# A change to a kernel

A Trainium2 kernel in Tile. Each change is traced through the code before it is run; then its result is given, and at the end why.

## The inputs

From the reference program:

~~~python
D_MODEL = 1024
BATCH = 1
SEQ = 512
DEPTH = 2
CTX_LEN = 256
GRID_W = 64
HEAD_DIM = 64
D_MIX = D_MODEL
N_GROUPS = 4
GROUP_W = D_MIX // N_GROUPS
EPS = 1e-6
ROPE_BASE = 10000.0
SWA_HEADS = GROUP_W // HEAD_DIM
SWA_KV_HEADS = SWA_HEADS // 2
SWA_WINDOW = 128
SWA_BLOCK = 128
SWA_Q = SWA_HEADS * HEAD_DIM
SWA_KV = SWA_KV_HEADS * HEAD_DIM
SWA_COLS = SWA_Q + 2 * SWA_KV
RET_HEADS = GROUP_W // HEAD_DIM
RET_W = RET_HEADS * HEAD_DIM
RET_CHUNK = 128
RET_EPS = 1e-5
RET_COLS = 4 * RET_W
RWKV_HEADS = GROUP_W // HEAD_DIM
RWKV_W = RWKV_HEADS * HEAD_DIM
RWKV_DECAY_LORA = 64
RWKV_A_LORA = 64
RWKV_GATE_LORA = 128
RWKV_EPS = 64e-5
RWKV_COLS = 3 * RWKV_W + RWKV_DECAY_LORA + RWKV_A_LORA + RWKV_GATE_LORA
MLA_HEADS = GROUP_W // HEAD_DIM
MLA_Q_LORA = 256
MLA_KV_LORA = 128
MLA_NOPE = 64
MLA_ROPE = 32
MLA_V = HEAD_DIM
MLA_QK = MLA_NOPE + MLA_ROPE
MLA_BLOCK = 128
MLA_COLS = MLA_Q_LORA + MLA_KV_LORA + MLA_ROPE
N_IN = SWA_COLS + RET_COLS + RWKV_COLS + MLA_COLS
~~~

The reference program's inputs, by name, type and shape:

~~~text
x: float32 [1, 512, 1024]
c: float32 [1, 1024]
ctx: float32 [1, 256, 1024]
c_ctx: float32 [1024]
ada_w: float32 [2, 1024, 6144]
ada_b: float32 [2, 6144]
pre_mix_g: float32 [2, 1024]
post_mix_g: float32 [2, 1024]
pre_mlp_g: float32 [2, 1024]
post_mlp_g: float32 [2, 1024]
w_in: float32 [2, 1024, 2976]
w_out: float32 [2, 1024, 1024]
swa_sink: float32 [2, 4]
ret_gn_g: float32 [2, 256]
rwkv_mu: float32 [2, 1024]
rwkv_w0: float32 [2, 2, 256]
rwkv_w_up: float32 [2, 2, 64, 256]
rwkv_a0: float32 [2, 2, 256]
rwkv_a_up: float32 [2, 2, 64, 256]
rwkv_g_up: float32 [2, 128, 256]
rwkv_kk: float32 [2, 256]
rwkv_ka: float32 [2, 256]
rwkv_rk: float32 [2, 4, 64]
rwkv_gn_g: float32 [2, 256]
mla_q_norm_g: float32 [2, 256]
mla_w_uq: float32 [2, 256, 384]
mla_kv_norm_g: float32 [2, 128]
mla_w_ukv: float32 [2, 128, 512]
mlp_w1: float32 [2, 1024, 4096]
mlp_w2: float32 [2, 4096, 1024]
~~~

## The kernel

This version passes the check below. Parts that the changes do not touch are left out, as marked.

~~~python
from contextlib import ExitStack
from itertools import chain
import numpy as np
import concourse.bass as bass
import concourse.tile as tile
from concourse import mybir
F32 = mybir.dt.float32
F32R = mybir.dt.float32r
BF16 = mybir.dt.bfloat16
AF = mybir.ActivationFunctionType
ALU = mybir.AluOpType
AX = mybir.AxisListType
PSUM = bass.MemoryType.PSUM
DRAM = bass.MemoryType.DRAM
DM = 1024
TC, TL, T = 256, 512, 768
EPS = 1e-6
C_DEC = float(np.exp(-0.5))
MLA_SCALE = 96.0 ** -0.5
CTX = (0, 256)
LAT = (256, 512)
SWA_Q, SWA_K, SWA_V = 0, 2, 3
RET_Q, RET_K, RET_V, RET_G = 4, 6, 8, 10
RW_R, RW_K, RW_V, RW_WD, RW_GD = 12, 14, 16, 18, 19
ML_Q, ML_KV = 20, 22
PRM = [("pre_mix_g", 8), ("pre_mlp_g", 8), ("ret_gn_g", 2), ("rwkv_mu", 8), ("rwkv_a0", 4), ("rwkv_kk", 2),
       ("rwkv_ka", 2), ("rwkv_rk", 2), ("rwkv_gn_g", 2), ("mla_q_norm_g", 2), ("mla_kv_norm_g", 1)]
def const_arrays():
    f = np.float32
    p = np.arange(128)
    same = (p[:, None] // 64) == (p[None, :] // 64)
# ... lines 32 to 42 left out
    L = 1
# ... lines 44 to 46 left out
        up, dn = blk & lo_s & ~lo_t, blk & ~lo_s & lo_t
# ... lines 48 to 65 left out
    def rope(n_tok, d_rot):
        d_ax = d_rot // 2
        inv = (f(10000.0) ** (-np.arange(0, d_ax, 2, dtype=f) / f(d_ax))).astype(f)
        tok = np.arange(n_tok)
        pos = np.stack([tok // 64, tok % 64], 0).astype(f)
        d = np.arange(d_rot)
        ax, half, fr = d // d_ax, (d // (d_ax // 2)) % 2, d % (d_ax // 2)
        ang = (pos[ax] * inv[fr][:, None]).astype(f)
        return np.cos(ang).astype(f), (np.sin(ang) * np.where(half == 0, -1, 1)[:, None]).astype(f)
# ... lines 75 to 89 left out
    return off, {"c_cst": cst, "c_ropea": np.ascontiguousarray(ropea), "c_roped": np.ascontiguousarray(roped),
                 "c_ret": np.ascontiguousarray(ret.reshape(2, 128, 512).astype(f)), "c_mask": np.ascontiguousarray(mk.astype(ml_dtypes.bfloat16))}
def merge(*streams):
    live = [[g, 0.0, float(tot)] for g, tot in streams]
    while live:
        z = min(live, key=lambda z: z[1] / z[2])
        try:
            z[1] += next(z[0])
        except StopIteration:
            live.remove(z)
def side_by_side(*gens):
    live = list(gens)
    while live:
        for g in list(live):
            try:
                yield next(g)
            except StopIteration:
                live.remove(g)
def run_all(g):
    for _ in g:
        pass
class Block:
    ND, NB = 17, 16
    def __init__(self, tc, I, O, coff, dbg=None):
        self.tc, self.nc, self.I, self.O, self.coff = tc, tc.nc, I, O, coff
        self.flip = 0
        self.uid = 0
    def mm(self, ps, lhsT, rhs, start, stop):
        self.nc.tensor.matmul(ps, lhsT, rhs, start=start, stop=stop)
    def tp(self, ps, x, ident):
        self.nc.tensor.matmul(ps, x, ident, start=True, stop=True, is_transpose=True)
    def rebank(self, one, two):
        self.pairs, self.free_banks = one, {1: list(range(one)), 2: list(two)}
    def pr(self, n=512):
        b = self.free_banks[1].pop(0)
        return self.ps[:, 512 * b:512 * b + n]
    def pb(self):
        b = self.free_banks[2].pop(0)
        return self.ps[:, 512 * b:512 * b + 1024]
    def ptok(self):
        return self.pb()[:, 256:1024]
    def done(self, ps):
        b = ps.offset % 4096 // 512
        if b < self.pairs:
            self.free_banks[1].append(b)
        else:
            self.free_banks[2].append(b - b % 2)
    def D(self, name, dt=F32):
        return self.mp.tile([128, 2, T], dt, tag="D", name=name, bufs=self.ND)
    def B(self, name, dt=F32):
        return self.mp.tile([128, 1024], dt, tag="B", name=name, bufs=self.NB)
    def W(self, name, n=1024):
        return self.mp.tile([128, n], F32, tag="wr", name=name, bufs=2)
    def row(self, name):
        return self.D(name).rearrange("p h x -> p (h x)")[:, 0:1024]
    def cc(self, name, rows=slice(0, 128)):
        o, n = self.coff[name]
        return self.cst[rows, o:o + n]
    def split(self, hi, lo, src, lo_eng=None):
        self.nc.scalar.copy(hi, src)
        (lo_eng or self.nc.vector).tensor_tensor(lo, src, hi.bitcast(F32), ALU.subtract)
    def lo_engine(self):
        self.flip += 1
        return self.nc.gpsimd if self.flip % 3 == 0 else self.nc.vector
    def rsqrt_small(self, ss, n, eps):
        nc = self.nc
        k = ss.shape[1]
        r = self.mp.tile([128, k], F32, tag="rs", name="rs", bufs=4)
        nc.gpsimd.tensor_scalar(r, ss, 1.0 / n, eps, ALU.mult, ALU.add)
        nc.gpsimd.tensor_tensor(r, r, self.mhalf[:, 0:1].broadcast_to([128, k]), ALU.pow)
        return r
    def head_rstd(self, blocks, tiles, mul, add, add_op, dst):
        nc, mp = self.nc, self.mp
        nb = len(blocks)
        ps = self.pr(12 * nb)
# ... lines 165 to 168 left out
        r = mp.tile([128, 24], F32, tag="hr", name="hr", bufs=2)[:, :12 * nb]
# ... lines 170 to 179 left out
        rr = mp.tile([24, 128], F32, tag="hrr", name="hrr", bufs=1)[0:12 * nb]
# ... lines 181 to 183 left out
        dd = self.dr.tile([nb, 2, T], F32, name=f"rstd{self.uid}")
        nc.sync.dma_start(dd.rearrange("q r (t x) -> (q r t) x", x=128), rr)
        for p in range(nb):
            for j in range(2):
                nc.sync.dma_start(dst[p][64 * j:64 * j + 64, 128 * t0:T], dd[p, j, 128 * t0:].partition_broadcast(64))
    def run(self):
        tc = self.tc
        with ExitStack() as es:
            en = es.enter_context
            self.cp = en(tc.tile_pool(name="const", bufs=1))
            self.mp = en(tc.tile_pool(name="main", bufs=1))
            self.ps = en(tc.tile_pool(name="psum", bufs=1, space=PSUM)).tile([128, 4096], F32, name="ps")
            self.rebank(4, (4, 6))
            self.dr = en(tc.tile_pool(name="dram", bufs=1, space=DRAM))
# ... lines 198 to 203 left out
    def start(self):
        nc, I = self.nc, self.I
        self.cst = self.cp.tile([128, I["c_cst"].shape[1]], F32, name="cst")
        nc.sync.dma_start(self.cst[:, 0:128], I["c_cst"][:, 0:128])
        rows = self.cp.tile([16, 128], F32, tag="rows", name="crows", bufs=2)
        nc.sync.dma_start(rows[0:8], I["c"].rearrange("o (k p) -> (o k) p", p=128))
        nc.sync.dma_start(rows[8:16], I["c_ctx"].rearrange("(k p) -> k p", p=128))
        self.mhalf = self.cp.tile([128, 1], F32, name="mhalf")
        nc.vector.memset(self.mhalf, -0.5)
        ps = self.pr(16)
        self.tp(ps, rows, self.cc("ident", slice(0, 16))[:, :16])
        th = self.cp.tile([128, 16], F32, name="cth")
        cs = self.cp.tile([128, 16], F32, name="ccs")
        nc.vector.tensor_copy(cs, ps)
        self.done(ps)
        nc.scalar.activation(th, cs, AF.Tanh, scale=0.5)
        nc.vector.tensor_scalar(th, th, 0.5, 0.5, ALU.mult, ALU.add)
        self.sil = self.cp.tile([128, 8, 32], F32, name="sil")
        nc.vector.memset(self.sil, 0.0)
        nc.vector.tensor_tensor(self.sil[:, :, 0:2].rearrange("p k s -> p s k"),
                                cs.rearrange("p (s k) -> p s k", s=2), th.rearrange("p (s k) -> p s k", s=2), ALU.mult)
        self.mod = [self.dr.tile([2, 6 * DM], F32, name=f"mod{l}") for l in range(2)]
        self.xs = [self.dr.tile([T, DM], F32, name=f"xs{i}") for i in range(3)]
        self.late = None
        xh = {}
        def rows(tl):
            for t in tl:
                xh[t] = self.row("x")
                nc.sync.dma_start(xh[t], self.x_src(0, t))
                self.x_norm(xh[t], xh[t], self.row("sq"))
        steps = self.ada(0, 0, "B", True)
        for k in range(4):
            next(steps)
        rows([2, 3, 4, 5])
        self.prm = [self.params(0)]
        ps = self.last_step(steps)
        nc.sync.dma_start(self.cst[:, 128:], I["c_cst"][:, 128:])
        rows([0, 1])
        mod = self.modulation(0, "pre_mix_g", ps.rearrange("p (q g e) -> p e g q", q=4, e=32)[:, 0:2])
        self.done(ps)
        self.hT = [self.D("hT", F32R) for _ in range(8)]
        self.make_hT(self.hT, xh, mod, [2, 3, 4, 5], self.row("v"))
        self.late = lambda: self.make_hT(self.hT, xh, mod, [0, 1], self.row("v"))
        self.prm.append(self.params(1))
        self.msk = self.cp.tile([128, 3, 128], BF16, name="msk")
        nc.sync.dma_start(self.msk, I["c_mask"])
    def last_step(self, g):
        while True:
            try:
                next(g)
            except StopIteration as e:
                return e.value
    def params(self, l):
        nc, I = self.nc, self.I
        n = sum(c for _, c in PRM)
        rows = self.cp.tile([n, 128], F32, tag="rows", name="prow", bufs=2)
        nc.sync.dma_start(rows, I["prm"][l])
        ps = self.pr(n)
        self.tp(ps, rows, self.cc("ident", slice(0, n))[:, :n])
        t = self.cp.tile([128, n], F32, name=f"prm{l}")
        nc.vector.tensor_copy(t, ps)
# ... lines 265 to 269 left out
        ex = self.cp.tile([128, 26], F32, name=f"prx{l}")
# ... lines 271 to 278 left out
        sk = self.cp.tile([128, 8], F32, name=f"sink{l}")
        nc.sync.dma_start(sk[:, 0:4], I["swa_sink"][l].partition_broadcast(128))
        nc.vector.tensor_scalar(sk[:, 4:8], sk[:, 0:4], -1.0, None, ALU.mult)
        d["sink"], d["nsink"] = sk[:, 0:4], sk[:, 4:8]
        return d
    def ada(self, l, part, tag, stay=False):
        nc, I = self.nc, self.I
        c0 = part * 2048
        ps = self.pr()
        bias = None
        def load_bias():
            bias = self.W("abias")[:, 0:512]
            for g in range(4):
                nc.sync.dma_start(bias[32 * g:32 * g + 32], I["ada_b"][l, c0 + 512 * g:c0 + 512 * g + 512].partition_broadcast(32))
            return bias
        if stay:
            bias = load_bias()
        for k in range(8):
            for h in range(2):
                w = self.B("adaw") if tag == "B" else self.W("adaw")
                nc.sync.dma_start(w, I["ada_w"][l, 128 * k:128 * k + 128, c0 + 1024 * h:c0 + 1024 * h + 1024])
                for j in range(2):
                    g = 2 * h + j
                    self.mm(ps[32 * g:32 * g + 32, :], self.sil[:, k, :], w[:, 512 * j:512 * j + 512], k == 0, k == 7)
            yield 1000
        if bias is None:
            bias = load_bias()
        nc.vector.tensor_tensor(bias, ps, bias, ALU.add)
        self.done(ps)
        if not stay:
            for g in range(4):
                nc.sync.dma_start(self.mod[l][:, c0 + 512 * g:c0 + 512 * g + 512], bias[32 * g:32 * g + 2, :])
            return
        ps = self.pr()
        for q in range(4):
            self.tp(ps[:, 128 * q:128 * q + 128], bias[:, 128 * q:128 * q + 128], self.cc("ident"))
        return ps
    def modulation(self, l, gname, src):
        nc = self.nc
        m = self.cp.tile([128, 32], F32, tag="modc", name="modc", bufs=1)
        nc.vector.tensor_copy(m.rearrange("p (s g q) -> p s g q", s=2, g=4), src)
        A = self.cp.tile([128, 2, 8], F32, tag="modA", name="modA", bufs=1)
        m4 = m.rearrange("p (s w k) -> p s w k", s=2, w=2)
        for s in range(2):
            nc.vector.scalar_tensor_tensor(A[:, s], m4[:, s, 1], 1.0, self.prm[l][gname], ALU.add, ALU.mult)
        return A, m4
    def mod_channels(self, l, which):
        nc = self.nc
        off, gname = ((0, "pre_mix_g") if which == 0 else (3072, "pre_mlp_g"))
        rows = self.cp.tile([32, 128], F32, tag="rows", name="mrows", bufs=2)
        for s in range(2):
            nc.sync.dma_start(rows[16 * s:16 * s + 16], self.mod[l][s, off:off + 2048].rearrange("(j p) -> j p", p=128))
        ps = self.pr(32)
        self.tp(ps, rows, self.cc("ident", slice(0, 32))[:, :32])
        mod = self.modulation(l, gname, ps.rearrange("p (s g q) -> p s g q", s=2, g=4))
        self.done(ps)
        return mod
    def x_norm(self, x, xhat, sq):
        nc = self.nc
        ss = self.mp.tile([128, 1], F32, tag="ss", name="ss", bufs=4)
        nc.scalar.activation(sq, x, AF.Square, accum_out=ss)
        r = self.rsqrt_small(ss, DM, EPS)
        nc.vector.tensor_scalar(xhat, x, r[:, 0:1], None, ALU.mult)
    def make_hT(self, hT, xh, mod, tl, room):
        nc = self.nc
        A, m4 = mod
        s, n, t0 = (1 if tl[0] < 2 else 0), 128 * len(tl), 128 * tl[0]
        cs = slice(t0, t0 + n)
        for k in range(8):
            ps = self.pr(n)
            for t in tl:
                self.tp(ps[:, 128 * t - t0:128 * t - t0 + 128], xh[t][:, 128 * k:128 * k + 128], self.cc("ident"))
            o = n * k % 1024
            v = room[:, o:o + n]
            nc.scalar.activation(v, ps, AF.Identity, bias=m4[:, s, 0, k:k + 1], scale=A[:, s, k:k + 1])
            self.done(ps)
            hi, lo = hT[k][:, 0, cs], hT[k][:, 1, cs]
            nc.vector.tensor_copy(hi, v)
            self.lo_engine().tensor_tensor(lo, v, hi.bitcast(F32), ALU.subtract)
    def load_w(self, src, shape, pool=None):
        nc = self.nc
        raw = self.mp.tile(shape, F32, tag="wr", name="wraw", bufs=2)
        nc.sync.dma_start(raw, src)
        if pool == "B":
            hi, lo = self.B("whi", F32R), self.B("wlo", F32R)
        else:
            hi = self.mp.tile(shape, F32R, tag="wh", name="whi", bufs=2)
            lo = self.mp.tile(shape, F32R, tag="wl", name="wlo", bufs=2)
        self.split(hi, lo, raw, self.lo_engine())
        return hi, lo
    def w_in(self, l, b):
        return self.load_w(self.I["w_in_b"][l, b], [128, 8, 128])
    def proj(self, ps, wh, wl, hT, segs):
        for t0, n in segs:
            s = slice(t0, t0 + n)
            for k in range(8):
                self.mm(ps[:, s], wh[:, k, :], hT[k][:, 0, s], k == 0, False)
                self.mm(ps[:, s], wh[:, k, :], hT[k][:, 1, s], False, False)
                self.mm(ps[:, s], wl[:, k, :], hT[k][:, 0, s], False, k == 7)
                if k % 2:
                    yield 2.5 * n
    def mixers(self, l, emit):
        self.rebank(4, (4, 6))
        self.sp = {}
        for nm, n in (("swa", 4), ("mla", 3), ("ret", 8)):
            self.sp[nm] = self.dr.tile([n, 128, T], F32, name=f"sp_{nm}{l}")
        self.sp["kpe"] = self.dr.tile([32, T], F32, name=f"sp_kpe{l}")
# ... lines 386 to 388 left out
        streams = [(self.rw.recur(), 200.0), (self.in_spilled(l, self.hT, emit), 115e3 if emit else 97e3)]
# ... lines 390 to 392 left out
    def in_spilled(self, l, hT, emit):
# ... lines 394 to 396 left out
        def stage():
            if st[1] == 0:
                st[0] = self.D("st")
            st[1] = 1 - st[1]
            return st[0][:, 1 - st[1]]
        def block(b, dst, full, scale):
            wh, wl = self.w_in(l, b)
            ps = self.ptok()
            segs = [LAT, CTX] if full or emit else [LAT]
            a = 0 if len(segs) == 2 else 256
            yield from self.proj(ps, wh, wl, hT, segs)
            o = stage()
            nc.scalar.activation(o[:, a:], ps[:, a:], AF.Copy, scale=scale)
            self.done(ps)
            nc.sync.dma_start(dst[:, a:], o[:, a:])
        yield from block(ML_Q, s["mla"][0], False, 1.0)
        yield from block(ML_Q + 1, s["mla"][1], False, 1.0)
        yield from block(ML_KV, s["mla"][2], True, 1.0)
        raw = self.mp.tile([128, 8, 32], F32, tag="wr", name="wraw", bufs=2)
        nc.sync.dma_start(raw, self.I["w_kpe"][l])
        w = self.mp.tile([128, 8, 64], F32R, tag="wh", name="whi", bufs=2)
        self.split(w[:, :, 0:32], w[:, :, 32:64], raw)
        ps = self.ptok()[0:64]
        for t0, n in (LAT, CTX):
            for k in range(8):
                for i in range(2):
                    self.mm(ps[:, t0:t0 + n], w[:, k, :], hT[k][:, i, t0:t0 + n], k == 0 and i == 0, k == 7 and i == 1)
                if k % 2:
                    yield 2.0 * n
# ... lines 426 to 430 left out
        for g in range(2):
            yield from block(SWA_Q + g, s["swa"][g], False, 0.125)
        yield from block(SWA_K, s["swa"][2], True, 1.0)
        yield from block(SWA_V, s["swa"][3], True, 1.0)
        for b in range(2):
            yield from block(RET_Q + b, s["ret"][b], False, 1.0)
            yield from block(RET_K + b, s["ret"][2 + b], True, 0.125)
            yield from block(RET_G + b, s["ret"][4 + b], False, 1.0)
            yield from block(RET_V + b, s["ret"][6 + b], True, 1.0)
    def attention(self, l, emit):
        merge((self.rw.tail(), 8.0), (self.mla_prep(l, emit), 16e3), (self.swa_prep(l, emit), 4e3))
        self.rebank(2, (2, 4, 6))
        rest = chain(self.rw.finish(), self.ret(l, emit), self.w_out(l, 0))
        streams = [(self.mla(l, emit), 58e3 if emit else 48e3), (self.swa(l, emit), 45e3 if emit else 38e3),
                   (rest, 40e3 if emit else 34e3)]
        if l == 0:
            streams.append((chain(*[self.ada(1, p, "W") for p in range(3)]), 24e3))
        merge(*streams)
    def ypair(self, key):
        self.y[key] = self.D("y", F32R)
        return self.y[key][:, 0], self.y[key][:, 1]
    def softmax(self, ps, n, nsink, sink, scale):
        nc, mp = self.nc, self.mp
        nm = mp.tile([128, 4], F32, tag="nm", name="nm", bufs=6)
        nc.vector.tensor_reduce(nm[:, 0:1], ps[:, :n], axis=AX.X, op=ALU.max, negate=True)
        if nsink is not None:
            nc.vector.tensor_tensor(nm[:, 0:1], nm[:, 0:1], nsink, ALU.min)
        else:
            nc.vector.tensor_tensor(nm[:, 0:1], nm[:, 0:1], scale, ALU.mult)
        p = self.B("prob")
        nc.scalar.activation(p[:, :n], ps[:, :n], AF.Exp, bias=nm[:, 0:1], scale=1.0 if scale is None else scale,
                             accum_out=nm[:, 1:2])
        self.done(ps)
        if nsink is not None:
            nc.scalar.activation(nm[:, 2:3], nm[:, 0:1], AF.Exp, bias=sink)
            nc.vector.tensor_tensor(nm[:, 1:2], nm[:, 1:2], nm[:, 2:3], ALU.add)
        nc.vector.reciprocal(nm[:, 3:4], nm[:, 1:2])
        nc.vector.tensor_scalar(p[:, :n], p[:, :n], nm[:, 3:4], None, ALU.mult)
        return p
    def transposed(self, p, n):
        pt = self.B("pt")
        nb = n // 128
        cuts = [0, nb] if nb <= 4 else [0, nb // 2, nb]
        for a, b in zip(cuts, cuts[1:]):
            ps = self.pr()
            for j in range(a, b):
                self.tp(ps[:, 128 * (j - a):128 * (j - a) + 128], p[:, 128 * j:128 * j + 128], self.cc("ident"))
# ... lines 478 to 483 left out
    def token_major(self, dst, x, how="ident"):
        ps = self.ptok()
        for t in range(6):
            if how == "ident":
                self.tp(ps[:, 128 * t:128 * t + 128], x[:, 128 * t:128 * t + 128], self.cc("ident"))
            else:
                self.mm(ps[:, 128 * t:128 * t + 128], x[:, 128 * t:128 * t + 128], self.cc(how), True, True)
        self.nc.scalar.copy(dst, ps)
        self.done(ps)
        return dst.rearrange("p (t c) -> p t c", t=6)
    def put_y(self, yh, yl, t0, n, ps):
        self.nc.scalar.copy(yh[:, t0:t0 + n], ps)
        self.nc.vector.tensor_tensor(yl[:, t0:t0 + n], ps, yh[:, t0:t0 + n].bitcast(F32), ALU.subtract)
# ... lines 497 to 511 left out
    def mla_prep(self, l, emit):
        nc, I = self.nc, self.I
# ... lines 514 to 519 left out
        C, S = rt[:, 0, 0:512], rt[:, 1, 0:512]
# ... lines 521 to 528 left out
        rq = self.cp.tile([128, 12], F32, tag="rq", name="rq", bufs=1)
# ... lines 530 to 550 left out
        rr = self.cp.tile([6, 128], F32, tag="rrow", name="rrow", bufs=1)
        nc.vector.tensor_copy(rr, pt[0:6])
        self.done(pt)
        dd = self.dr.tile([T], F32, name=f"rkv{l}")
        nc.sync.dma_start(dd.rearrange("(t x) -> t x", x=128), rr)
        nc.sync.dma_start(rk, dd.partition_broadcast(128))
        def rotate(x, r):
            ps = self.pr(512)
            self.mm(ps[r], self.cc("permd", r)[:, r], x[r, 256:], True, True)
            nc.vector.tensor_tensor(tmp[r], ps[r], S[r], ALU.mult)
            self.done(ps)
            nc.gpsimd.tensor_tensor(x[r, 256:], x[r, 256:], C[r], ALU.mult)
            nc.vector.tensor_tensor(x[r, 256:], x[r, 256:], tmp[r], ALU.add)
        def up_q(b):
            ps = self.ptok()
            for t0, n in segs:
                for k in range(2):
                    self.mm(ps[:, t0:t0 + n], wuq[:, k, 128 * b:128 * b + 128], qd[:, k, t0:t0 + n], k == 0, k == 1)
            return ps
# ... lines 570 to 573 left out
        ps = up_q(2)
# ... lines 575 to 606 left out
    def mla(self, l, emit):
        q, k, v, rq = self.mq, self.mk, self.mv, self.mrq
        def scores(key, j):
            hp, t = key
            h, nk = 2 * hp + j, 256 if t < 2 else 768
            ps = self.ptok()
            for c0, n in ([CTX] if t < 2 else [CTX, LAT]):
                self.mm(ps[:, c0:c0 + n], q[h][0:96, 128 * t:128 * t + 128], k[h][0:96, c0:c0 + n], True, True)
            return self.softmax(ps, nk, None, None, rq[:, t:t + 1]), nk
        def values(key, pts, nk):
            hp, t = key
            if ("mla", hp) not in self.y:
                self.ypair(("mla", hp))
            y = self.y["mla", hp]
            po = self.pr(128)
            for kb in range(nk // 128):
                for j in range(2):
                    self.mm(po[64 * j:64 * j + 64, :], v[:, kb, 64 * (2 * hp + j):64 * (2 * hp + j) + 64],
                            pts[j][:, kb, :], kb == 0, kb == nk // 128 - 1)
            self.put_y(y[:, 0], y[:, 1], 128 * t, 128, po)
            self.done(po)
        units = [((hp, t), j) for hp in range(2) for t in (range(6) if emit else range(2, 6)) for j in range(2)]
        return self.attend(units, scores, values)
    def swa_prep(self, l, emit):
        nc, I, s = self.nc, self.I, self.sp
# ... lines 632 to 651 left out
    def swa(self, l, emit):
        d = self.prm[l]
        qq, k, v = self.swt
        blocks = lambda t: [0, 1] + ([b for b in (t - 1, t, t + 1) if 2 <= b < 6] if t >= 2 else [])
        def scores(key, j):
            g, t = key
            kb = blocks(t)
            n = 128 * len(kb)
            r = slice(64 * j, 64 * j + 64)
            ps = self.ptok()
            qs = qq[r, g, 128 * t:128 * t + 128]
            self.mm(ps[:, 0:256], qs, k[r, 0:256], True, True)
            if t >= 2:
                self.mm(ps[:, 256:n], qs, k[r, 128 * kb[2]:128 * kb[-1] + 128], True, False)
                ms = [(i, 1 if b == t - 1 else 2) for i, b in enumerate(kb) if b >= 2 and b != t]
                for m, (i, w) in enumerate(ms):
                    self.mm(ps[:, 128 * i:128 * i + 128], self.msk[:, 0, :], self.msk[:, w, :], False, m == len(ms) - 1)
            h = 2 * j + g
            return self.softmax(ps, n, d["nsink"][:, h:h + 1], d["sink"][:, h:h + 1], None), n
        def values(key, pts, n):
            g, t = key
            kb = blocks(t)
            if ("swa", g) not in self.y:
                self.ypair(("swa", g))
            y = self.y["swa", g]
            po = self.pr(128)
            for i, b in enumerate(kb):
                for j in range(2):
                    self.mm(po[64 * j:64 * j + 64, :], v[:, b, 64 * j:64 * j + 64], pts[j][:, i, :], i == 0, i == len(kb) - 1)
            self.put_y(y[:, 0], y[:, 1], 128 * t, 128, po)
            self.done(po)
        units = [((g, t), j) for g in range(2) for t in (range(6) if emit else range(2, 6)) for j in range(2)]
        return self.attend(units, scores, values)
    def ret(self, l, emit):
        nc, I = self.nc, self.I
# ... lines 687 to 693 left out
        for hp in range(2):
# ... lines 695 to 727 left out
            S, U = cjx(self.B("rS")[:, 0:T]), cjx(pu)
# ... lines 729 to 737 left out
            P = []
# ... lines 739 to 771 left out
    def gate_row(self, l, s, off, gname):
        nc = self.nc
        g, t = self.row("gate"), self.row("gain")
        nc.sync.dma_start(g, self.mod[l][s, off:off + 1024].partition_broadcast(128))
        nc.sync.dma_start(t, self.I[gname][l].partition_broadcast(128))
        nc.gpsimd.tensor_tensor(g, g, t, ALU.mult)
        return g
    def closing(self, l, which, src, dst, mod, hT, room):
        nc = self.nc
        gates = {c: self.gate_row(l, c, *which) for c in range(2 if l == 0 else 1)}
        prev, pairs, xh = [], [], {}
        row1 = lambda: self.mp.tile([128, 1], F32, tag="ss", name="ss", bufs=4)
        def finish_rows():
            t, y, x, sq, ss, free = prev.pop()
            r = self.rsqrt_small(ss, DM, EPS)
            nc.vector.scalar_tensor_tensor(sq, y, r[:, 0:1], gates[int(t < 2)], ALU.mult, ALU.mult)
            if free:
                self.done(y)
            nc.vector.tensor_tensor(x, x, sq, ALU.add)
            nc.sync.dma_start(dst(t), x)
            if hT is None:
                return lambda: None
            s2 = row1()
            nc.scalar.activation(sq, x, AF.Square, accum_out=s2)
            def scale():
                r2 = self.rsqrt_small(s2, DM, EPS)
                nc.vector.tensor_scalar(sq, x, r2[:, 0:1], None, ALU.mult)
                xh[t] = sq
                if t % 2:
                    pairs.append([t - 1, t])
            return scale
        def step(t, y=None, add=None, free=False):
            if pairs:
                self.make_hT(hT, xh, mod, pairs.pop(), room())
            scale = finish_rows() if prev else (lambda: None)
            if t is None:
                scale()
                if pairs:
                    self.late = lambda: self.make_hT(hT, xh, mod, pairs.pop(), room())
                return
            x, sq, ss = self.row("x"), self.row("sq"), row1()
            nc.sync.dma_start(x, src(t))
            if add is not None:
                nc.vector.tensor_tensor(y, y, add, ALU.add)
                self.done(add)
            nc.scalar.activation(sq, y, AF.Square, accum_out=ss)
            scale()
            prev.append((t, y, x, sq, ss, free))
        return step
    def x_src(self, l, t):
        if l == 0:
            return self.I["ctx"][0, 128 * t:128 * t + 128] if t < 2 else self.I["x"][0, 128 * (t - 2):128 * (t - 1)]
        return self.xs[1][128 * t:128 * t + 128]
    ORDER = [("mla", 0), ("mla", 1), ("swa", 0), ("swa", 1), ("ret", 0), ("ret", 1), ("rwkv", 0), ("rwkv", 1)]
    def w_out(self, l, half):
        if half == 0:
            self.wo = {}
        for j in range(8):
            raw = self.W("wraw")[:, 0:512]
            self.nc.sync.dma_start(raw, self.I["w_out_k"][l, j][:, 512 * half:512 * half + 512])
            w = self.B("wo", F32R).rearrange("p (h c) -> p h c", h=2)
            self.split(w[:, 0], w[:, 1], raw, self.lo_engine())
            self.wo[half, j] = w
            yield 500
    def out(self, l, emit):
        nc = self.nc
        tiles = [2, 3, 4, 5] + ([0, 1] if emit else [])
        run_all(self.w_out(l, 1))
        mod = self.mod_channels(l, 1)
        self.hT = [self.y[key] for key in self.ORDER]
        yp = {}
        def half(t, nh):
            if t not in yp:
                yp[t] = self.pb()
            ps = yp[t][:, 512 * nh:512 * nh + 512]
            ts_ = slice(128 * t, 128 * t + 128)
            for j, key in enumerate(self.ORDER):
                y, w = self.y[key], self.wo[nh, j]
                self.mm(ps, y[:, 0, ts_], w[:, 0], j == 0, False)
                self.mm(ps, y[:, 0, ts_], w[:, 1], False, False)
                self.mm(ps, y[:, 1, ts_], w[:, 0], False, j == 7)
        tile_of = lambda d: lambda t: d[128 * t:128 * t + 128]
        step = self.closing(l, (2048, "post_mix_g"), lambda t: self.x_src(l, t), tile_of(self.xs[2 * l]), mod, self.hT,
                            lambda: self.row("v"))
        half(tiles[0], 0)
        half(tiles[1], 0)
        for t in tiles:
            if t != tiles[0] and t != tiles[1]:
                half(t, 0)
            half(t, 1)
            step(t, yp[t], free=True)
        step(None)
    def mlp(self, l, emit):
        nc, I = self.nc, self.I
        tiles = [2, 3, 4, 5] + ([0, 1] if emit else [])
        hT = self.hT
        ya = {}
        a0 = 0 if emit else 256
        NS = 8
        def up(sc, down_sc):
            f, wd = [], []
            segs = [LAT] if sc else [(256, 256), (512, 256)]
            segs = segs + [CTX] if emit else segs
            ahead = {}
            if self.late:
                for b in range(2):
                    ahead[b] = *self.load_w(I["w1_b"][l, b], [128, 8, 128]), self.ptok()
                    run_all(self.proj(ahead[b][2], *ahead[b][:2], hT, segs[:len(segs) - 1]))
                self.late()
                self.late = None
            for b in range(4):
                if sc < NS and b not in ahead:
                    wh, wl = self.load_w(I["w1_b"][l, 4 * sc + b], [128, 8, 128])
                if down_sc >= 0:
                    r0 = 512 * down_sc + 128 * b
                    wd.append(self.load_w(I["mlp_w2"][l, r0:r0 + 128, :], [128, 1024], "B"))
                if sc == NS:
                    continue
                ff = self.D("f", F32R)
                if b in ahead:
                    wh, wl, ps = ahead[b]
                    run_all(self.proj(ps, wh, wl, hT, segs[-1:]))
                else:
                    ps = self.ptok()
                    run_all(self.proj(ps, wh, wl, hT, segs))
                fh, fl = ff[:, 0, a0:], ff[:, 1, a0:]
                if b % 2 == 0:
                    rr = self.D("fr")
                fr = rr[:, b % 2, a0:]
                nc.scalar.activation(fr, ps[:, a0:], AF.Relu)
                self.done(ps)
                nc.scalar.activation(fh, fr, AF.Square)
                nc.gpsimd.tensor_tensor(fr, fr, fr, ALU.mult)
                nc.vector.tensor_tensor(fl, fr, fh.bitcast(F32), ALU.subtract)
                f.append(ff)
            return f, wd
        def down(sc, f, wd, after=None):
            for t in tiles:
                ts_ = slice(128 * t, 128 * t + 128)
                ps = self.pb()
                for nh in range(2):
                    cs = slice(512 * nh, 512 * nh + 512)
                    for b in range(4):
                        wh, wl = wd[b]
                        self.mm(ps[:, cs], f[b][:, 0, ts_], wh[:, cs], b == 0, False)
                        self.mm(ps[:, cs], f[b][:, 0, ts_], wl[:, cs], False, False)
                        self.mm(ps[:, cs], f[b][:, 1, ts_], wh[:, cs], False, b == 3)
                if after:
                    after(t, ya[t], add=ps)
                    continue
                if sc == 0:
                    ya[t] = self.B("ya")
                    nc.vector.tensor_copy(ya[t], ps)
                else:
                    nc.vector.tensor_tensor(ya[t], ya[t], ps, ALU.add)
                self.done(ps)
            if after:
                after(None)
        def body():
            f, _ = up(0, -1)
            for sc in range(NS):
                yield 1
                fn, wd = up(sc + 1, sc)
                yield 1
                if sc == NS - 1:
                    mod = None
                    if l == 0:
                        mod = self.mod_channels(1, 0)
                        self.hT = [self.D("hT", F32R) for _ in range(8)]
                    tile_of = lambda d: lambda t: d[128 * t:128 * t + 128]
                    dst = tile_of(self.xs[1]) if l == 0 else lambda t: self.O["out"][0, 128 * (t - 2):128 * (t - 1)]
                    after = self.closing(l, (5120, "post_mlp_g"), tile_of(self.xs[2 * l]), dst, mod, self.hT if l == 0 else None,
                                         lambda: self.B("v"))
                    down(sc, f, wd, after)
                else:
                    down(sc, f, wd)
                f = fn
        run_all(body())
class Rwkv:
    def __init__(self, K, l, emit):
        self.K, self.l, self.emit = K, l, emit
        self.nc, self.mp, self.d = K.nc, K.mp, K.prm[l]
    def project(self, hT):
        K, nc, mp, d = self.K, self.nc, self.mp, self.d
        I, l = K.I, self.l
        self.dv = K.dr.tile([2, 128, T], F32, name=f"sp_rwv{l}")
        self.ds = K.dr.tile([2, 128, T], F32, name=f"sp_rws{l}")
        self.do = K.dr.tile([2, 128, 2, T], F32, name=f"sp_rwo{l}")
        self.dsg = K.dr.tile([128, T], F32, name=f"sp_rwg{l}")
        self.k, self.kh, self.r, wa = K.D("rwk"), K.D("rwkh"), K.D("rwr"), K.D("rwa")
        self.wa = wa[:, 0]
        v = K.D("rwv")
        a0 = 0 if self.emit else 256
        blocks = [(2, RW_K, True, "k"), (3, RW_K + 1, True, "k"), (6, RW_WD, True, "wa"), (0, RW_R, False, "r"),
                  (1, RW_R + 1, False, "r"), (4, RW_V, True, "v"), (5, RW_V + 1, True, "v"), (7, RW_GD, False, "sg")]
        ahead = {}
        for b, c0, full, nm in blocks[:2]:
            ahead[b] = *K.w_in(l, c0), K.ptok()
            run_all(K.proj(ahead[b][2], *ahead[b][:2], hT, [LAT]))
        K.late()
        K.late = None
        norm = None
        for b, c0, full, nm in blocks:
            segs = [LAT, CTX] if full or self.emit else [LAT]
            a = 0 if len(segs) == 2 else 256
            if b in ahead:
                wh, wl, ps = ahead[b]
                run_all(K.proj(ps, wh, wl, hT, [CTX]))
            else:
                wh, wl = K.w_in(l, c0)
                ps = K.ptok()
                run_all(K.proj(ps, wh, wl, hT, segs))
            if norm:
                next(norm, 0)
            zs = K.D("zs")
            z, s = zs[:, 0], zs[:, 1]
# ... lines 988 to 1021 left out
    def tables(self):
        K, nc, mp = self.K, self.nc, self.mp
        I, l = K.I, self.l
# ... lines 1025 to 1029 left out
        self.E = mp.tile([128, 2, 2, 2, 66], F32, tag="E", name="E", bufs=1)
# ... lines 1031 to 1043 left out
    def normalise(self):
        K, nc, d = self.K, self.nc, self.d
        sq = K.D("ksq")
        for p in range(2):
            nc.vector.tensor_scalar(self.kh[:, p], self.k[:, p], d["rwkv_kk"][:, p:p + 1], None, ALU.mult)
            nc.scalar.activation(sq[:, p], self.kh[:, p], AF.Square)
        pair = [sq[:, 0], sq[:, 1]]
        yield from K.head_rstd(pair, list(range(6)), 1.0, 1e-12, ALU.max, pair)
        for p in range(2):
            nc.vector.tensor_tensor(self.kh[:, p], self.kh[:, p], sq[:, p], ALU.mult)
    def iclr(self, tiles, ta):
        K, nc = self.K, self.nc
        ps = K.pr(512).rearrange("p (d q x) -> p d q x", d=2, q=2)
        ta = ta.rearrange("p (d q x) -> p d q x", d=2, q=2)
        for dr in range(2):
            for p in range(2):
                t0 = 128 * tiles[dr]
                K.mm(ps[:, dr, p], self.wup[64:128, 256 * dr + 128 * p:256 * dr + 128 * p + 128], self.wa[64:128, t0:t0 + 128], True, True)
                nc.scalar.activation(ta[:, dr, p], ps[:, dr, p], AF.Tanh, bias=self.d["a05"][:, 2 * dr + p:2 * dr + p + 1], scale=0.5)
        K.done(ps)
        return ta
# ... lines 1065 to 1083 left out
    def front(self, u, tiles, un):
# ... lines 1085 to 1087 left out
        ps = K.pr(512)
# ... lines 1089 to 1093 left out
        nc.scalar.activation(lw, lw, AF.Tanh, scale=0.5)
        nc.gpsimd.tensor_scalar(lw, lw, -0.5 * C_DEC, -0.5 * C_DEC, ALU.mult, ALU.add)
        ps = K.pr(512)
# ... lines 1097 to 1100 left out
        E = self.E.rearrange("p d q c x -> p (d q c) x")
# ... lines 1102 to 1105 left out
        wc = mp.tile([128, 2, 2, 2, 1], F32, tag="wc", name="wc", bufs=3)
# ... lines 1107 to 1111 left out
        KR = K.B("KR").rearrange("p (d q c w x) -> p d q c w x", d=2, q=2, c=2, w=2)
# ... lines 1113 to 1120 left out
        BK = K.B("BK").rearrange("p (d q c w x) -> p d q c w x", d=2, q=2, c=2, w=2)
# ... lines 1122 to 1135 left out
    def gram(self, un):
        K, nc = self.K, self.nc
        KR, BK = un["KR"], un["BK"]
        G = K.D("G").rearrange("p d (w z x) -> p d w z x", w=3, z=4)
# ... lines 1140 to 1166 left out
    def inverse(self, u, un):
# ... lines 1168 to 1181 left out
        L = 2
# ... lines 1183 to 1216 left out
    def steps(self, u, tiles, un):
# ... lines 1218 to 1224 left out
        for step in range(2):
# ... lines 1226 to 1255 left out
            if emit:
# ... lines 1257 to 1263 left out
                ot = mp.tile([128, 2, 2, 64], F32, tag="ot", name="ot", bufs=1)
# ... lines 1265 to 1267 left out
            if not last:
                wb = lambda r, dr: wc[r, dr, :, cs[dr], :].broadcast_to([r.stop - r.start, 2, 64])
                tmp = mp.tile([128, 2, 2, 64], F32, tag="sn", name="sn", bufs=1)
# ... lines 1271 to 1281 left out
                S = Sn
# ... lines 1283 to 1287 left out
        self.tiles = tiles = [(orders[0][u], orders[1][u]) for u in range(6)]
# ... lines 1289 to 1305 left out
    def tail(self):
        yield from self.steps(5, self.tiles[5], self.un[5])
    def finish(self):
        K, nc, d = self.K, self.nc, self.d
        tq0 = 0 if self.emit else 256
        segs = [LAT, CTX] if self.emit else [LAT]
        sx = K.D("fin")
        sg, gup = sx[:, 0], sx[:, 1, 0:256]
        nc.sync.dma_start(sg[:, tq0:], self.dsg[:, tq0:])
        nc.sync.dma_start(gup, K.I["rwkv_g_up"][self.l])
        for p in range(2):
            (of, ob), (bo, bs) = ([x[:, 0], x[:, 1]] for x in [K.D("fin") for _ in range(2)])
            nc.sync.dma_start(of[:, tq0:], self.do[0][:, p, tq0:])
            nc.sync.dma_start(ob[:, tq0:], self.do[1][:, p, tq0:])
            nc.sync.dma_start(bo[:, tq0:], self.dv[p][:, tq0:])
            nc.sync.dma_start(bs[:, tq0:], self.ds[p][:, tq0:])
            nc.gpsimd.tensor_tensor(bo[:, tq0:], bo[:, tq0:], bs[:, tq0:], ALU.mult)
            nc.vector.tensor_tensor(of[:, tq0:], of[:, tq0:], ob[:, tq0:], ALU.add)
            sq = K.B("fsq")
            nc.scalar.activation(sq[:, tq0:T], of[:, tq0:], AF.Square)
            yield 500
            yield from K.head_rstd([sq], list(range(tq0 // 128, 6)), 1.0 / 64, 64e-5, ALU.add, [ob])
            yield 1000
            y = of[:, tq0:]
            nc.vector.scalar_tensor_tensor(y, y, d["rwkv_gn_g"][:, p:p + 1], ob[:, tq0:], ALU.mult, ALU.mult)
            nc.vector.tensor_tensor(y, y, bo[:, tq0:], ALU.add)
            yh, yl = K.ypair(("rwkv", p))
            for t0, n in segs:
                ps = K.pr(n)
                K.mm(ps, gup[:, 128 * p:128 * p + 128], sg[:, t0:t0 + n], True, True)
                nc.vector.tensor_tensor(of[:, t0:t0 + n], of[:, t0:t0 + n], ps, ALU.mult)
                K.done(ps)
                K.put_y(yh, yl, t0, n, of[:, t0:t0 + n])
            yield 1300
_INS = ["x", "c", "ctx", "c_ctx", "ada_w", "ada_b", "post_mix_g", "post_mlp_g", "swa_sink", "rwkv_w0", "rwkv_w_up",
# ... lines 1341 to 1361 left out
def kernel(**inputs):
# ... lines 1363 to 1367 left out
    I = {}
    for name, a in arrays.items():
        I[name] = nc.dram_tensor(f"in_{name}_dram", a.shape, mybir.dt.from_np(a.dtype), kind="ExternalInput").ap()
    O = {"out": nc.dram_tensor("out_0_dram", (1, TL, DM), F32, kind="ExternalOutput").ap()}
# ... lines 1372 to 1376 left out
~~~

## The check

Each version is built for the chip and then run in the instruction-level simulator with its race detector on. The run must end, and the outputs must be finite and agree with the reference within bounds. A version can fail by a data race, a semaphore race, a deadlock, NaN or inf, wrong values, a read of memory that it has not written, or a refusal by the build. The simulator fills memory that was never written with NaN and refuses most reads of bytes that still belong to an earlier tile. Tile gives a tile its slot at its first write; tiles of one tag take their slots in the order in which the code first writes them, while other ready work may be reordered; a deadlock over slots is found when the kernel is built.

## Change 1, to the kernel above

~~~diff
--- before.py
+++ after.py
@@ -868,25 +868,19 @@
         ya = {}
         a0 = 0 if emit else 256
         NS = 8
-        def up(sc, down_sc):
-            f, wd = [], []
+        def up(sc, bs, f, wd):
             segs = [LAT] if sc else [(256, 256), (512, 256)]
             segs = segs + [CTX] if emit else segs
             ahead = {}
             if self.late:
-                for b in range(2):
+                for b in bs:
                     ahead[b] = *self.load_w(I["w1_b"][l, b], [128, 8, 128]), self.ptok()
                     run_all(self.proj(ahead[b][2], *ahead[b][:2], hT, segs[:len(segs) - 1]))
                 self.late()
                 self.late = None
-            for b in range(4):
-                if sc < NS and b not in ahead:
+            for b in bs:
+                if b not in ahead:
                     wh, wl = self.load_w(I["w1_b"][l, 4 * sc + b], [128, 8, 128])
-                if down_sc >= 0:
-                    r0 = 512 * down_sc + 128 * b
-                    wd.append(self.load_w(I["mlp_w2"][l, r0:r0 + 128, :], [128, 1024], "B"))
-                if sc == NS:
-                    continue
                 ff = self.D("f", F32R)
                 if b in ahead:
                     wh, wl, ps = ahead[b]
@@ -896,15 +890,17 @@
                     run_all(self.proj(ps, wh, wl, hT, segs))
                 fh, fl = ff[:, 0, a0:], ff[:, 1, a0:]
                 if b % 2 == 0:
-                    rr = self.D("fr")
-                fr = rr[:, b % 2, a0:]
+                    self.rr = self.D("fr")
+                fr = self.rr[:, b % 2, a0:]
                 nc.scalar.activation(fr, ps[:, a0:], AF.Relu)
                 self.done(ps)
                 nc.scalar.activation(fh, fr, AF.Square)
                 nc.gpsimd.tensor_tensor(fr, fr, fr, ALU.mult)
                 nc.vector.tensor_tensor(fl, fr, fh.bitcast(F32), ALU.subtract)
                 f.append(ff)
-            return f, wd
+                r0 = 512 * sc + 128 * b
+                wd.append(self.load_w(I["mlp_w2"][l, r0:r0 + 128, :], [128, 1024], "B"))
+                yield 1
         def down(sc, f, wd, after=None):
             for t in tiles:
                 ts_ = slice(128 * t, 128 * t + 128)
@@ -925,14 +921,17 @@
                 else:
                     nc.vector.tensor_tensor(ya[t], ya[t], ps, ALU.add)
                 self.done(ps)
+                yield 1
             if after:
                 after(None)
         def body():
-            f, _ = up(0, -1)
+            f, wd = [], []
+            yield from up(0, [0, 1], f, wd)
+            yield from up(0, [2, 3], f, wd)
             for sc in range(NS):
-                yield 1
-                fn, wd = up(sc + 1, sc)
-                yield 1
+                fn, wn = [], []
+                if sc < NS - 1:
+                    yield from up(sc + 1, [0, 1] if sc < NS - 2 else [0, 1, 2, 3], fn, wn)
                 if sc == NS - 1:
                     mod = None
                     if l == 0:
@@ -942,10 +941,12 @@
                     dst = tile_of(self.xs[1]) if l == 0 else lambda t: self.O["out"][0, 128 * (t - 2):128 * (t - 1)]
                     after = self.closing(l, (5120, "post_mlp_g"), tile_of(self.xs[2 * l]), dst, mod, self.hT if l == 0 else None,
                                          lambda: self.B("v"))
-                    down(sc, f, wd, after)
+                    yield from down(sc, f, wd, after)
                 else:
-                    down(sc, f, wd)
-                f = fn
+                    yield from down(sc, f, wd)
+                    if sc < NS - 2:
+                        yield from up(sc + 1, [2, 3], fn, wn)
+                f, wd = fn, wn
         run_all(body())
 class Rwkv:
     def __init__(self, K, l, emit):
~~~

### Trace

1. The diff, hunk by hunk.
- Hunk 1: `up` becomes a generator over a list `bs` and appends to the caller's `f`, `wd`. The `ahead` loop runs over `bs`. The w2 load under `down_sc` and the `sc == NS` exit are removed. Touches tags "wr", "wh", "wl" (bufs=2 each), "B" (16 slots), "D" (17 slots), PSUM pairs from `ptok`.
- Hunk 2: `rr` becomes `self.rr`. The w2 load for rows `512 * sc + 128 * b` follows each block b, two "B" tiles per call.
- Hunk 3: `down` yields after each tile. `body` starts with `up(0, [0, 1])` and `up(0, [2, 3])`, then per sc issues `up(sc + 1, [0, 1])`, or all four blocks at sc = 6.
- Hunk 4: `yield from down`, then `up(sc + 1, [2, 3])` for sc < 6; `f, wd = fn, wn`.

2. Coverage and indices. Does every `down(sc)` get four f and four wd of its own sc? sc=0: both opening calls fill f0..f3 and w2 rows 0, 128, 256, 384. During sc=0, `up(1, [0, 1])` comes before `down(0)` and `up(1, [2, 3])` after it, rows 512..1023. sc=3 fills fn for 4 the same way. sc=6: `sc < NS - 2` is false, so `up(7, [0, 1, 2, 3])` loads rows 3584..4095 before `down(6)`. sc=7: no `up`, `down(7, f, wd, after)`. List order is b order in each case, so `f[b]` meets `wd[b]`, and the values are those of the old pairing.

3. `self.late` and `self.rr`. `late` is set by `step(None)` only if pairs remain; the first call has bs = [0, 1], so `I["w1_b"][l, b]` equals block `4 * 0 + b`. The second call finds `self.late = None` and an empty `ahead`. `self.rr` is created at b = 0 and b = 2, the first element of each list, before `self.rr[:, b % 2, a0:]` is written by the Relu and read by Square. No printed line uses `self.rr` for anything else.

4. PSUM. `attention` leaves `rebank(2, (2, 4, 6))`: pairs 2, 4, 6 and single banks 0, 1. `ahead` holds two pairs and returns each at `self.done(ps)`. `down` takes one pair per tile and returns it, on the last trip through `self.done(add)`. No generator is suspended while holding a pair: each new `yield` follows a `done`. The free lists never empty.

5. The `down` generator with `after`. The `continue` skips the `yield`, but the function remains a generator and `yield from` runs it through `after(None)`. Nothing is dropped.

6. "wr", "wh", "wl". In the first call with `late`: raw w1 b0, raw w1 b1, then raw w2 b0, raw w2 b1. Each raw is read only by `self.split`, so a "wr" slot frees once its hi and lo are written. The w2 raw needs two "B" slots for that: `hi, lo = self.B("whi", F32R), self.B("wlo", F32R)`. A stall on "B" therefore holds a "wr" slot. "wh"/"wl" free after a block's last `proj`.

7. "B" live count, layer 0 (emit true, `tiles = [2, 3, 4, 5, 0, 1]`; `gates` ranges over 2 for l == 0, matching context tiles). `NB = 16`. The `ya[t] = self.B("ya")` tiles, six of them, are first written in `down(0)` and last read in `down(7)` by `after(t, ya[t], add=ps)`. In the old code `up(sc + 1, sc)` loaded only wd(sc): 8 + 6 = 14 at the peak, with 2 left for `self.B("v")`.

8. First trip, in order of first write. Opening calls: wd(0), 8 tiles. `up(1, [0, 1])`: 4 more, total 12. `down(0)`: ya[2], ya[3], ya[4], ya[5] take slots 13 to 16. ya[0] is the 17th. The 16 `wo` tiles of `out` are all read by then, and no other "B" tile lives here, so 16 is the full supply. Which holder can release before ya[0] is written?
- wn tiles (4): last read in `down(1)`.
- ya[2..5]: last read in `down(7)`.
- wd(0) tiles (8): every tile t reads all eight, `wh[:, cs]` and `wl[:, cs]` for b in 0..3, so they release after the matmuls of the last tile, t = 1.

9. Can the matmuls of t = 1 run without the copy into ya[0]? `nc.vector.tensor_copy(ya[0], ps)` reads the pair of t = 0; t = 1 calls `self.pb()`, which pops the front of a FIFO list of three pairs. With the list [A, B, C] at entry: t=2 A, t=3 B, t=4 C, t=5 A, t=0 B, t=1 C. The matmuls of t = 1 write C, whose last reader is the copy into ya[4], which has its slot. They do not depend on the ya[0] copy. They finish, wd(0) releases eight slots, ya[0] and ya[1] get theirs. With reordering of ready work allowed, this trip does not close a cycle, although 18 tiles are named.

10. Middle trips, sc = 1. Held: ya 6, wd(1) b0, b1 4; after `down(0)`, `up(1, [2, 3])` adds 4: total 14. `up(2, [0, 1])` asks for 4 more with 2 free. b0 gets hi and lo (16). The split of w2 b1 must await the release of wd(1), which needs all matmuls of `down(1)`. Those need f(1), wd(1), both written, and pairs released by the Relu of `up(1)` b3 and of `up(2)` b0 and b1, whose w1 raws come before the stalled one, or by `ya[t] += ps` on VectorE, which needs no new slot. The stalled raw holds one "wr" slot, and `down(1)` uses none. The scheduler can defer the split past `down(1)`; no cycle here, and the same holds for sc = 2..5.

11. sc = 6. Held: ya 6 + wd(6) 8 = 14. `up(7, [0..3])` names 8 more: b0 fits (16). Raw order in "wr": w1 b0, w2 b0, w1 b1, w2 b1 (stalls, holds a slot), w1 b2 (other slot, frees), w2 b2 (stalls, holds the second), w1 b3 awaits a slot. `down(6)` depends on f(6), wd(6) and PSUM pairs. The pairs matter: all eight banks are one tile `self.ps`, and order on them follows program order. `up(7)` b3 calls `ptok()` and `down(6)` then rotates through all three pairs: list [A, B, C] gives b0 A, b1 B, b2 C, b3 A, leaving [B, C, A]; `down(6)` t=2 B, t=3 C, t=4 A. The matmuls of t=4 write A after the Relu of b3 reads it, a write-after-read edge.

12. Following that chain. `down(6)` t=4 needs Relu b3, which needs `proj` b3, which needs the split of raw w1 b3, which needs a "wr" slot. The two slots hold raw w2 b1 and raw w2 b2, written earlier in tag order. They release after their splits, which need "B" slots. The 16 are held by ya (6, until `down(7)`), wn b0 (2, until `down(7)`) and wd(6) (8, until t = 1 of `down(6)`; all six tiles read them, t=4 included). TensorE t=4 thus depends on a release that depends on t=4 itself. Every edge is a data or slot dependency, so no reordering breaks it.

13. Remaining places. "D": eight hT, f(6) four, f(7) four, and fr make 17, the same set as the old code at this point. Layer 1 has four ya: 4 + 8 + 8 = 20 named, but it is reached later. No new operand kinds and no pool size change appear.

14. Weighing. Indices, names and PSUM free lists hold, and steps 9 and 10 resolve only through deferral. Step 12 is a closed cycle over "wr", "B" and a PSUM pair in layer 0 at sc = 6, present on every schedule. The forecast is a slot deadlock reported when the kernel is built.

Verdict before the run: it deadlocks (chance of passing: 5 in 100).

### Result

The version deadlocked.

~~~text
DeadlockException: Deadlock detected!
Tile whi_9861 (needed by I-9863, InstTensorCopy from kernel.py::149) is waiting for a slot of tag 'B' of pool 'main' (bufs=16); all of that tag's slots are held by whi_9384, whi_9449, whi_9665, whi_9730, whi_9796, wlo_9385, wlo_9450, wlo_9666, wlo_9731, wlo_9797, ya_7411, ya_7437, ya_7463, ya_7489, ya_7515, ya_7541.
Tile wraw_9931 (needed by I-9932, InstDMACopy from kernel.py::361) is waiting for a slot of tag 'wr' of pool 'main' (bufs=2); all of that tag's slots are held by wraw_9859, wraw_9925.
If the tiles on a line above must be live at the same time, raise bufs= for their tag or give some of them another tag.
  line 1373, in kernel: with tile.TileContext(nc) as tc:
~~~

## Trying a fix

Step 12 already found this fault. `whi_9861` is block 1's w2 half of `up(7, [0, 1, 2, 3])`, refused a seventeenth "B" slot. `wraw_9859` and `wraw_9925` are the stalled w2 raws of blocks 1 and 2, and `wraw_9931` is block 3's w1 raw. The four-block list set it off.

~~~diff
--- before.py
+++ after.py
@@ -932,5 +932,5 @@
                 fn, wn = [], []
                 if sc < NS - 1:
-                    yield from up(sc + 1, [0, 1] if sc < NS - 2 else [0, 1, 2, 3], fn, wn)
+                    yield from up(sc + 1, [0, 1], fn, wn)
                 if sc == NS - 1:
                     mod = None
@@ -945,6 +945,5 @@
                 else:
                     yield from down(sc, f, wd)
-                    if sc < NS - 2:
-                        yield from up(sc + 1, [2, 3], fn, wn)
+                    yield from up(sc + 1, [2, 3], fn, wn)
                 f, wd = fn, wn
         run_all(body())
~~~

At sc = 6 only block 1's w2 split can now wait before `down(6)`. It holds one "wr" slot, and no matmul of `down(6)` needs it, exactly as in the earlier trips. Blocks 2 and 3 follow once wd(6) can release. `down(7)` then holds 8 + 6 = 14 "B" tiles, leaving two for "v", as before the change. Layer 1 names 4 + 8 + 4 = 16. The remaining risk is the unreached closing and layer 1, whose "D" set is unchanged; it weighs little. Chance of passing: 90 in 100.

The patched version passed the check.

The run confirms that with blocks 2 and 3 of `up(7)` issued after `down(6)` the build ends, and both layers and the closing agree with the reference in the simulator; the patched version was not run on a chip. The patch cures the fault for the check. It gives up the early issue of those two blocks on the last trip. The two hunks were not tested apart.

## Why change 1 failed

The rule comes from the check's statement and the code: a tag's tiles take slots in first-write order and hold them until their last use, so tiles needed by that last use must not queue behind tiles that wait for its release. The original kernel loaded only wd(sc) before `down(sc)`: 6 `ya` and 8 weight tiles, 14 of the 16 "B" slots.

On a chip. The build stops while the instructions are being ordered, so no program exists and nothing reaches a chip.

The trace in hindsight. Steps 11 and 12 decided it.

Step 4 is false in "No generator is suspended while holding a pair": with `self.late` set, the yield after b = 0 comes while `ahead[1]` still holds one pair. It is harmless under `run_all(body())`.

Step 7 (emit true) and step 8 ("no other "B" tile lives here") rested on left-out lines. The six `ya` bear out the first; the holder list, taken at sc = 6, shows no other "B" tile there, but it does not show the first trip. The patched version keeps the form of the earlier trips and passed, so the deferrals of steps 9 and 10 resolve. Layer 1's count of 20 in step 13 was never reached; in the patched version it is 16, and that was built and run.

To carry over. When a change moves weight loads ahead of the loop that releases the previous set, count the live tiles of the tag at each trip, including specially cased last trips. Where the count exceeds bufs, follow the stalled staging slots and the PSUM rotation to see whether the releasing reader depends on them.
